# A change to a kernel

A Trainium2 kernel in Tile. Each change is traced through the code before it is run; then its result is given, and at the end why.

## The inputs

From the reference program:

~~~python
D_MODEL = 1024
BATCH = 1
SEQ = 256
DEPTH = 2
CONV_DIM = 512
CONV_WIDTH = 3
RET_HEADS = 4
RET_HEAD_DIM = 128
RET_DIM = RET_HEADS * RET_HEAD_DIM
GLA_HEADS = 4
GLA_KEY_HEAD_DIM = 64
GLA_VAL_HEAD_DIM = 128
GLA_KEY_DIM = GLA_HEADS * GLA_KEY_HEAD_DIM
GLA_VAL_DIM = GLA_HEADS * GLA_VAL_HEAD_DIM
GLA_GATE_RANK = 16
GLA_GATE_TAU = 16.0
N_BRANCHES = 3
CHUNK = 64
D_FF = (((8 * D_MODEL + 2) // 3 + 255) // 256) * 256
ROPE_BASE = 10000.0
EPS = 1e-6
IN_COLS = 3 * CONV_DIM + 4 * RET_DIM + 2 * GLA_KEY_DIM + 2 * GLA_VAL_DIM + GLA_GATE_RANK + N_BRANCHES * D_MODEL
GRID_W = 64
CTX_LEN = 256
CONV_K = 31
MLSTM_HEADS = 4
MLSTM_DIM = 1024
MLSTM_HEAD_DIM = MLSTM_DIM // MLSTM_HEADS
MLSTM_CHUNK = 64
M_INIT = -1e30
ATTN_HEADS = 8
ATTN_KV_HEADS = 2
ATTN_GROUP = ATTN_HEADS // ATTN_KV_HEADS
ATTN_HEAD_DIM = 64
ATTN_DIM = ATTN_HEADS * ATTN_HEAD_DIM
KV_DIM = ATTN_KV_HEADS * ATTN_HEAD_DIM
Q_BLOCK = 128
ROPE_THETA = 10000.0
D_FF_2 = 2816
FFN_CONV_K = 3
N_BRANCH = 3
def setup_inputs(seed=0):
    out = dict(first_inputs(seed))
    for name, value in second_inputs(seed + 1).items():
        if name != "x":
            out[name + "_2"] = value
    return out
def setup_inputs(seed=0):
    import zlib
    import numpy as np
    out = dict(_drawn_inputs(seed))
    spreads = {}
    factors = {'ada_b_2': 4.141,
     'norm1_w_2': 8.0,
     'norm2_w_2': 8.0,
     'branch_gate_b_2': 8.0,
     'conv_dw_b_2': 8.0,
     'conv_ln_w_2': 8.0,
     'conv_ln_b_2': 8.0,
     'mlstm_norm_w_2': 8.0,
     'q_norm_w_2': 8.0,
     'k_norm_w_2': 8.0,
     'ffn_conv_b_2': 8.0}
    for name, (base, spread) in spreads.items():
        noise = np.random.default_rng([zlib.crc32(name.encode()), seed]).standard_normal(out[name].shape)
        drawn = base * np.exp(spread * noise) if base else spread * noise
        out[name] = jnp.asarray(drawn.astype(out[name].dtype))
    for name, factor in factors.items():
        out[name] = (out[name] * factor).astype(out[name].dtype)
    return out
~~~

## The kernel

This version passes the check below. Parts that the changes do not touch are left out, as marked.

~~~python
import math
from contextlib import ExitStack
import numpy as np
import concourse.bass as bass
from concourse import mybir
F32 = mybir.dt.float32
F32R = mybir.dt.float32r
I32 = mybir.dt.int32
U8 = mybir.dt.uint8
AF = mybir.ActivationFunctionType
ALU = mybir.AluOpType
AX = mybir.AxisListType
# ... lines 13 to 21 left out
def _bits(value, width, count):
    from fractions import Fraction
    parts, rest = [], Fraction(value)
    for _ in range(count):
        if rest == 0:
            parts.append(0.0)
# ... lines 28 to 31 left out
        parts.append(float(part))
        rest -= part
    return parts
def _two_pi():
    from fractions import Fraction
    return 2 * Fraction(31415926535897932384626433832795028841971693993751058209749445923, 10**64)
class Vectors:
    def __init__(self):
        self.at, self.cols, self.n = {}, [], 0
    def add(self, name, a):
        a = np.asarray(a)
        if a.ndim == 1:
            a = a.reshape(-1, 128)
        self.at[name] = (self.n, a.shape[0])
        self.n += a.shape[0]
        self.cols.append(a)
    def array(self):
        return np.ascontiguousarray(np.concatenate(self.cols, 0).T)
# ... lines 50 to 52 left out
    def add(self, *spec):
        if spec not in self.at:
            self.at[spec] = self.off
            self.specs.append(spec)
            self.off += 128 * spec[3] * spec[5]
            assert self.off <= self.total
        return self.at[spec]
# ... lines 60 to 65 left out
            w = inputs[name][l, r0 : r0 + 128 * kt, c0 : c0 + width]
            out[at : at + n].reshape(128, kt, width)[:] = w.reshape(kt, 128, width).transpose(1, 0, 2)
            at += n
        return out
class Kern:
# ... lines 71 to 78 stand in the diff
        self.stream, self.ada_stream = stream, ada_stream
        self.taps = taps or {}
        self.parts = parts
        self.uid = 0
# ... lines 83 to 92 stand in the diff
        return f"{s}{self.uid}"
    def u(self, name, dt=F32, n=512):
        if name in self.TEMPS:
            t = self.p_t.tile([128, 512], dt, tag="t", name=self.nm(name))
        else:
# ... lines 98 to 111 left out
    def sm(self, name, n=16):
        return self.p_s.tile([128, 16], F32, tag="s", name=self.nm(name))[:, 0:n]
    def mm(self, name):
        return self.p_ps.tile([128, 512], F32, tag="mm", name=self.nm(name))
    def aux(self, name):
        return self.p_aux.tile([128, 512], F32, tag="aux", name=self.nm(name))
    def pv(self, name):
        return self.p_pv.tile([128, 512], F32, tag="pv", name=self.nm(name))
# ... lines 120 to 122 left out
    def cols(self, name):
        at, n = self.vec.at[name]
        return self.vecs[:, at : at + n]
# ... lines 126 to 128 left out
    def load(self, at, n, stream="stream"):
        with self.tc.high_priority(offset=self.PRE_DMA):
            raw = self.p_w.tile([128, 1024], F32, tag="raw", name=self.nm("raw"), bufs=self.RAW)[:, 0:n]
            self.nc.sync.dma_start(raw, self.d[stream][at : at + 128 * n].rearrange("(p n) -> p n", p=128))
        return raw
    def halve(self, raw, n):
        nc = self.nc
        with self.tc.high_priority(offset=self.PRE_SPLIT):
            hi = self.p_w.tile([128, 1024], F32R, tag="whi", name=self.nm("whi"))[:, 0:n]
            lo = self.p_w.tile([128, 1024], F32R, tag="wlo", name=self.nm("wlo"))[:, 0:n]
            nc.scalar.activation(hi, raw, AF.Copy)
            nc.vector.tensor_tensor(out=lo, in0=raw, in1=hi.bitcast(F32), op=ALU.subtract)
        return hi, lo
    def chunk(self, name, l, r0, kt, c0, width):
        n = kt * width
        raw = self.load(self.stream.add(name, l, r0, kt, c0, width), n)
        return [t.rearrange("p (k c) -> p k c", k=kt) for t in self.halve(raw, n)]
    def mmT(self, out, w, xh, xl, cs=slice(0, 128), first=True, last=True):
        wh, wl = w
        kt = len(xh)
        mm = self.nc.tensor.matmul
        for k in range(kt):
            mm(out, wh[:, k, cs], xh[k], start=first and k == 0, stop=False)
# ... lines 152 to 155 left out
    def mmK(self, out, w, xh, xl, first=True, last=True):
        wh, wl = w
        kt = len(xh)
        mm = self.nc.tensor.matmul
        for k in range(kt):
            mm(out, xh[k], wh[:, k, :], start=first and k == 0, stop=False)
# ... lines 162 to 174 left out
    def squares(self, srcs):
        nc = self.nc
        sqs = []
        for j, s in enumerate(srcs):
# ... lines 179 to 187 left out
    def rs_cols(self, parts, mean_ones):
        nc = self.nc
        V = nc.vector
        ps = self.aux("st")
        for i, p in enumerate(parts):
            for tt in range(2):
                nc.tensor.matmul(ps[:, 2 * tt : 2 * tt + 2], p[:, tt * 128 : (tt + 1) * 128], mean_ones, start=i + tt == 0, stop=i == len(parts) - 1 and tt == 1)
        return self.rs_diags(ps[:, 0:4:2], 1.0)
    def rs_diags(self, x, scale):
# ... lines 197 to 200 left out
        for _ in range(3):
            for tt in range(2):
                c = slice(tt, tt + 1)
# ... lines 204 to 206 left out
        for tt in range(2):
            V.tensor_scalar(dg[tt], self.ident, y[:, tt : tt + 1], None, ALU.mult)
        return dg
    def spread(self, dg):
        ps = self.aux("rsb")
        for t in range(2):
            self.nc.tensor.matmul(ps[:, t * 128 : (t + 1) * 128], self.ones, dg[t], start=True, stop=True)
        return ps[:, 0:256]
    def setup(self, es):
        tc, nc, d = self.tc, self.nc, self.d
        MS = bass.MemoryType
# ... lines 218 to 224 stand in the diff
        self.p_g = es.enter_context(tc.tile_pool(name="pg", bufs=6))
        pool = lambda n, b: es.enter_context(tc.tile_pool(name=n, bufs=b))
        self.p_k = pool("pk", 1)
        self.p_v = pool("pv", 6)
        self.p_kc = pool("pkc", 4)
# ... lines 230 to 232 left out
        self.p_ps = es.enter_context(tc.tile_pool(name="pps", bufs=3, space=MS.PSUM))
        self.p_aux = es.enter_context(tc.tile_pool(name="paux", bufs=3, space=MS.PSUM))
        self.p_pv = es.enter_context(tc.tile_pool(name="ppv", bufs=2, space=MS.PSUM))
# ... lines 236 to 239 left out
        with tc.high_priority(offset=5000):
# ... lines 241 to 243 left out
        self.mats = c.tile([128, 128], F32, name="mats")
        nc.scalar.dma_start(self.mats, d["ident"])
        self.ident = self.mats
        self.one256 = c.tile([128, 256], F32, name="one256")
        nc.gpsimd.memset(self.one256, 1.0)
# ... lines 249 to 258 stand in the diff
        c2 = self.c2.rearrange("p (s k) -> p k s", s=2)
# ... lines 260 to 304 stand in the diff
        self.gmask = self.p_g2.tile([128, 8, 128], U8, tag="Am", name=self.nm("Am"))
        self.a2 = kc()[0:16].rearrange("p (l c) -> p l c", l=2)
        cs = kc()
        self.cos1, self.sin1 = cs[:, 0:256], cs[:, 256:512]
    def b1_masks(self):
# ... lines 310 to 318 left out
    def b1_tables(self):
        nc, d = self.nc, self.d
        pi_ = self.u("posi", I32, n=256)
        nc.scalar.dma_start(pi_, d["positions"].to_broadcast([128, 256]))
# ... lines 323 to 372 left out
    def b1_norm(self, wname):
        A, V = self.nc.scalar, self.nc.vector
        st = {}
        hl = [(self.u("xh", F32R), self.u("xl", F32R)) for _ in range(4)]
        with self.tc.high_priority(offset=self.PRE_NORM):
            for j, (hi, lo) in enumerate(hl):
# ... lines 379 to 391 stand in the diff
            dg = self.rs_cols(parts, self.m1024)
        xw = []
        for j in range(4):
            t = self.u("xw")
# ... lines 396 to 398 left out
        yield from self.until(now + self.T2)
        hl = [(self.hu("hh"), self.hu("hl")) for _ in range(4)]
        with self.tc.high_priority(offset=self.PRE_NORM):
            rs = self.spread(dg)
            st["rs"] = self.u("rsc", n=256)
            A.activation(st["rs"], rs, AF.Copy)
            for j in range(4):
                v3 = xw[j].rearrange("p (a t) -> p a t", a=2)
                V.tensor_tensor(out=v3, in0=rs[:, None, :].to_broadcast([128, 2, 256]), in1=v3, op=ALU.mult)
                A.activation(hl[j][0], xw[j], AF.Copy)
            for j in range(4):
                V.tensor_tensor(out=hl[j][1], in0=xw[j], in1=hl[j][0].bitcast(F32), op=ALU.subtract)
        st["HL"] = self.pairs(hl)
        yield
    def scaled(self, out, ps, st, by=1.0):
        rs = st["rs"][:, None, :].to_broadcast([128, 2, 256])
        v3 = lambda t: t.rearrange("p (a t) -> p a t", a=2)
        self.nc.vector.scalar_tensor_tensor(v3(out), v3(ps), by, rs, ALU.mult, ALU.mult)
    def b1_post(self, wname, proj):
# ... lines 418 to 420 left out
        def pairs():
            for j in range(4):
                ps = proj(j)
                t = self.gu("mo")
                with self.tc.high_priority(offset=self.PRE_NORM):
# ... lines 426 to 429 left out
        parts = self.squares(pairs())
        with self.tc.high_priority(offset=self.PRE_NORM):
            dg = self.rs_cols(parts, self.m1024)
        with self.tc.high_priority(offset=self.PRE_NORM):
            rs = self.spread(dg)
        mult = lambda j: V.tensor_tensor(out=ms[j], in0=rs[:, None, :].to_broadcast([128, 2, 256]), in1=ms[j], op=ALU.mult)
        add = lambda e, j: e.tensor_tensor(out=self.x_pair(j), in0=ms[j], in1=self.x_pair(j), op=ALU.add)
        with self.tc.high_priority(offset=self.PRE_NORM):
# ... lines 438 to 445 left out
    def hl(self, src, name, scale=None):
        nc = self.nc
        hi, lo = self.u(name + "h", F32R), self.u(name + "l", F32R)
        if scale is None:
            nc.scalar.activation(hi, src, AF.Copy)
            nc.vector.tensor_tensor(out=lo, in0=src, in1=hi.bitcast(F32), op=ALU.subtract)
        else:
            nc.scalar.activation(hi, src, AF.Copy, scale=scale)
            nc.vector.scalar_tensor_tensor(lo, src, scale, hi.bitcast(F32), ALU.mult, ALU.subtract)
        return hi, lo
    def b1_pairT(self, l, c0, H, L, name="w_in"):
        ps = self.mm("pj")
        if name in ("w_out", "w_out_2"):
            ws = [self.chunk(name, l, 0, 8, c0 + a * 128, 128) for a in range(2)]
            for k in (slice(0, 6), slice(6, 8)):
                for a, (wh, wl) in enumerate(ws):
                    self.mmT(ps[:, a * 256 : a * 256 + 256], (wh[:, k], wl[:, k]), H[k], L[k], first=k.start + a == 0, last=k.stop + a == 9)
                self.tick()
            return ps
        for a in range(2):
            w = self.chunk(name, l, 0, 8, c0 + a * 128, 128)
            self.mmT(ps[:, a * 256 : a * 256 + 256], w, H, L)
            self.tick()
            if "ffn" in name:
                self.ada_beat()
        return ps
    def b1_tok(self, l, c0, H, L, name="w_in"):
        ps = self.mm("pk")
        for s in range(2):
            w = self.chunk(name, l, s * 512, 4, c0, 256)
            for tt in range(2):
                sl = slice(tt * 128, tt * 128 + 128)
                self.mmK(ps[:, tt * 256 : tt * 256 + 256], w, [h[:, sl] for h in H[4 * s : 4 * s + 4]], [h[:, sl] for h in L[4 * s : 4 * s + 4]], first=s == 0 and tt == 0, last=s == 1 and tt == 1)
            self.tick()
        return ps
    def down(self, l, j, H, L, name):
        ps = self.mm("dn")
        for r, kt in ((0, 8), (8, 8), (16, 6)):
            for a in range(2):
                w = self.chunk(name, l, r * 128, kt, (2 * j + a) * 128, 128)
# ... lines 486 to 493 stand in the diff
        t = self.u(name)
        nc.scalar.activation(t, ps, AF.Tanh, scale=0.5)
        nc.vector.scalar_tensor_tensor(t, t, 1.0, ps, ALU.add, ALU.mult)
        return t
    def b1_layer(self, l, ahead):
# ... lines 499 to 502 left out
        H, L, st = self.b1_norm(f"norm_mix_pre{l}")
# ... lines 504 to 507 left out
        self.mmT(pa[0:16, 0:256], w, H, L, cs=slice(0, 16))
        self.tick()
        pq = self.b1_pairT(l, GQ, H, L)
        pk = self.b1_pairT(l, GK, H, L)
        self.drain("norm")
        H, L = st["HL"]
        gla = {"q": self.u("gq"), "k": self.u("gk")}
        ga = self.u("ga", n=256)
        V.tensor_tensor(out=ga[0:16], in0=pa[0:16, 0:256], in1=st["rs"][0:16], op=ALU.mult)
        self.later("gla", self.gla_decay(l, ga, gla))
        self.scaled(gla["q"], pq, st, 0.125)
        self.scaled(gla["k"], pk, st)
        self.later("gla", self.gla_scores(gla))
# ... lines 521 to 529 left out
        for nm, c0 in (("q", RQ), ("k", RK)):
            for g in range(2):
                ps = self.b1_pairT(l, c0 + 256 * g, H, L)
                p3 = ps.rearrange("p (a t) -> p a t", a=2)
                t1, t2 = self.u("r1"), self.u("r2")
                bc = lambda t, lo=0, hi=128: t[lo:hi, None, :].to_broadcast([hi - lo, 2, 256])
                v = lambda t, lo=0, hi=128: t[lo:hi].rearrange("p (a t) -> p a t", a=2)
                V.tensor_tensor(out=v(t1), in0=p3, in1=bc(self.cos1), op=ALU.mult)
                V.tensor_tensor(out=v(t2, 0, 64), in0=p3[64:128], in1=bc(self.sin1, 64, 128), op=ALU.mult)
                V.tensor_tensor(out=v(t2, 64, 128), in0=p3[0:64], in1=bc(self.sin1, 0, 64), op=ALU.mult)
# ... lines 540 to 548 left out
        self.later("ret", self.ret_scores(rot, gla))
        sgr = [self.silu_gate(self.b1_pairT(l, RG + 256 * g, H, L)) for g in range(2)]
        self.later("ret", self.ret_out(l, gla, rv, sgr, yB))
        sgg = [self.silu_gate(self.b1_pairT(l, GR + 256 * g, H, L)) for g in range(2)]
        self.later("gla", self.gla_out(l, gla, gv, sgg, yC))
        yA = []
        for g in range(2):
            ps = self.b1_pairT(l, CU + 256 * g, H, L)
            cu = self.u("cu")
            A.activation(cu, ps, AF.Copy)
            ps = self.b1_pairT(l, CC + 256 * g, H, L)
# ... lines 560 to 569 left out
            ps = self.b1_pairT(l, CB + 256 * g, H, L)
            V.tensor_tensor(out=y, in0=ps, in1=y, op=ALU.mult)
            yA.append(self.hl(y, "ya"))
        macc = [None] * 4
        def gates(b, j):
            ps = self.b1_pairT(l, GT + 1024 * b + 256 * j, H, L)
# ... lines 576 to 578 left out
        def branch(b, j, y, gt):
# ... lines 580 to 584 left out
            for a in range(2):
                self.mmT(ps[:, a * 256 : a * 256 + 256], (wh, wl), xh, xl, cs=slice(a * 128, a * 128 + 128))
# ... lines 587 to 594 left out
        self.drain("ret")
# ... lines 596 to 600 left out
        self.drain("gla")
        mh, ml = [], []
        for j in range(4):
# ... lines 604 to 606 left out
            hi, lo = self.u("mgh", F32R), self.u("mgl", F32R)
            A.activation(hi, macc[j], AF.Copy, scale=0.5)
            V.scalar_tensor_tensor(lo, macc[j], 0.5, hi.bitcast(F32), ALU.mult, ALU.subtract)
            for a in range(2):
                mh.append(hi[:, a * 256 : a * 256 + 256])
                ml.append(lo[:, a * 256 : a * 256 + 256])
        self.b1_post(f"norm_mix_post{l}", lambda j: self.b1_pairT(l, 256 * j, mh, ml, "w_out"))
# ... lines 614 to 631 stand in the diff
            hi, lo = self.hl(s, "f", 0.5)
# ... lines 633 to 641 stand in the diff
    def gla_decay(self, l, ga, gla):
        nc = self.nc
        V, A, T = nc.vector, nc.scalar, nc.tensor
        a2 = self.a2[:, l]
        pl = self.aux("gl")
# ... lines 647 to 649 left out
        for a in range(2):
            sl = slice(a * 256, a * 256 + 256)
            A.activation(ab[:, sl], pl[:, sl], AF.Abs, bias=self.col(f"gla_b{l}", a))
            V.tensor_scalar(mn[:, sl], pl[:, sl], self.col(f"gla_b{l}", a), 0.0, ALU.add, ALU.min)
# ... lines 654 to 657 left out
        for a in range(2):
            sl = slice(a * 256, a * 256 + 256)
            V.tensor_tensor_scan(cum[:, sl], self.one256, mn[:, sl], 0.0, ALU.mult, ALU.add)
        gla["cum"] = cum
        yield
    def gla_scores(self, gla):
        nc = self.nc
        V, A, G, T = nc.vector, nc.scalar, nc.gpsimd, nc.tensor
        gq, gk, cum = gla["q"], gla["k"], gla["cum"]
        S = [self.u("S0"), self.u("S1")]
        S01 = self.u("S01")
        gla["S"], gla["S01"] = S, S01
        lv = [None, 64, 32, 16, 8, 4, 2, 1, 128]
        for i, h in enumerate(lv):
            if h is None:
                q, k = gq, gk
            else:
# ... lines 675 to 678 left out
                V.tensor_tensor(out=e4, in0=c4, in1=c4[:, :, h - 1 : h].to_broadcast([128, 2 * n, 2 * h]), op=ALU.subtract)
# ... lines 680 to 686 left out
            if h == 128:
                for par in range(2):
                    ps = self.pv("gs")
                    pr = slice(64 * par, 64 * par + 64)
# ... lines 691 to 693 left out
            else:
                for par in range(2):
                    ps = self.pv("gs")
                    pr = slice(64 * par, 64 * par + 64)
# ... lines 698 to 701 left out
                    for jt in range(2):
                        dst = S[jt].rearrange("p (a b t) -> p a b t", a=2, b=2)[:, :, par, :]
                        src = ps[:, jt * 256 : jt * 256 + 256].rearrange("p (a t) -> p a t", a=2)
                        if h is None:
                            V.tensor_tensor(out=dst, in0=src, in1=self.ident[:, None, :].to_broadcast([128, 2, 128]), op=ALU.mult)
                        else:
                            V.copy_predicated(dst, self.gmask[:, i, None, :].to_broadcast([128, 2, 128]), src)
            yield
    def gn_finish(self, o_tok, wname, sg, center, name, res):
# ... lines 711 to 713 left out
        for tt in range(2):
# ... lines 715 to 717 left out
            if center:
                mu = self.sm("mu", 4)
                V.tensor_reduce(mu, o3, AX.X, ALU.add)
                V.tensor_scalar(mu, mu, 1.0 / 128, None, ALU.mult)
                V.tensor_tensor(out=c3, in0=o3, in1=mu[:, :, None].to_broadcast([128, 4, 128]), op=ALU.subtract)
# ... lines 723 to 727 left out
            V.tensor_reduce(v, sq.rearrange("p (h v) -> p h v", h=4), AX.X, ALU.add)
# ... lines 729 to 731 left out
            V.tensor_tensor(out=c3, in0=c3, in1=y[:, :, None].to_broadcast([128, 4, 128]), op=ALU.mult)
# ... lines 733 to 735 left out
        for g in range(2):
            ps = self.aux("ot")
            for a in range(2):
                for tt in range(2):
                    T.transpose(ps[:, a * 256 + tt * 128 : a * 256 + tt * 128 + 128], on[tt][:, (2 * g + a) * 128 : (2 * g + a) * 128 + 128], self.ident)
            t = self.u("yt")
            V.tensor_tensor(out=t, in0=ps, in1=sg[g], op=ALU.mult)
            hi, lo = self.u(name + "h", F32R), self.u(name + "l", F32R)
            for a in range(2):
                sl = slice(a * 256, a * 256 + 256)
                w = self.col(wname, 2 * g + a)
                A.activation(hi[:, sl], t[:, sl], AF.Copy, scale=w)
                V.scalar_tensor_tensor(lo[:, sl], t[:, sl], w, hi[:, sl].bitcast(F32), ALU.mult, ALU.subtract)
            res.append((hi, lo))
            yield
    def ret_scores(self, rot, st):
        nc = self.nc
        V, T = nc.vector, nc.tensor
        st["P"] = []
        for h in range(4):
# ... lines 756 to 764 left out
            st["P"].append(p)
            yield
    def ret_out(self, l, st, rv, sgr, out):
        T = self.nc.tensor
        P = st["P"]
        o = [self.pv("ro"), self.pv("ro")]
# ... lines 771 to 779 left out
        yield from self.gn_finish(o, f"ret_gn_w{l}", sgr, True, "yb", out)
    def gla_out(self, l, st, gv, sgg, out):
        T = self.nc.tensor
        S, S01 = st["S"], st["S01"]
        o = [self.pv("go"), self.pv("go")]
# ... lines 785 to 795 left out
        yield from self.gn_finish(o, f"gla_gn_w{l}", sgg, False, "yc", out)
    def tick(self):
        self.now += 1
        for lane in self.lanes.values():
# ... lines 800 to 805 left out
    def drain(self, lane):
        for g in self.lanes[lane]:
            for _ in g:
                self.now += 1
        self.lanes[lane] = []
    def until(self, now):
        while self.now < now:
            yield
    def later(self, lane, g):
        self.lanes[lane].append(g)
# ... lines 816 to 845 left out
        self.hw = k("hw", 124)
        V.tensor_scalar(self.hw, self.cols(f"conv_dw_w{l}"), 0.5, None, ALU.mult)
        self.hn = k("hn", 8)
        V.tensor_scalar(self.hn, self.cols(f"mlstm_norm{l}"), 0.5, None, ALU.mult)
        wr = k("wr", 128)
# ... lines 851 to 855 left out
    def b2_norm(self, key, l, i, s):
# ... lines 857 to 871 left out
        hl = [(self.hu("hh"), self.hu("hl")) for _ in range(4)]
        sh = 0 if i == 0 else 24
        b = lambda k: self.mods[:, l, sh + k, s : s + 1]
        for j in range(4):
            v3 = xw[j].rearrange("p (a t) -> p a t", a=2)
            V.tensor_tensor(out=v3, in0=rs[:, None, :].to_broadcast([128, 2, 256]), in1=v3, op=ALU.mult)
            for a in range(2):
                sl = slice(a * 256, a * 256 + 256)
                A.activation(hl[j][0][:, sl], xw[j][:, sl], AF.Identity, bias=b(2 * j + a))
        for j in range(4):
            for a in range(2):
                sl = slice(a * 256, a * 256 + 256)
# ... lines 884 to 886 left out
    def b2_pairT(self, l, c0, H, L, name="w_in_2"):
        if len(H) == 8:
            return self.b1_pairT(l, c0, H, L, name)
        ps = self.mm("pj")
# ... lines 891 to 898 left out
        H, L = [], []
        for hi, lo in hl:
# ... lines 901 to 904 left out
    def conv_tail(self, l, z, out):
# ... lines 906 to 908 left out
        for g in range(2):
            d0, d1 = self.u("dw"), self.u("dv")
            for a in range(2):
                i = 2 * g + a
                sl = slice(a * 256, a * 256 + 256)
# ... lines 914 to 939 left out
        parts = []
# ... lines 941 to 948 left out
        for g in range(2):
            t = dw[g]
            V.tensor_tensor(out=v3(t), in0=v3(t), in1=b3(rs), op=ALU.mult)
            for a in range(2):
                sl = slice(a * 256, a * 256 + 256)
                A.activation(t[:, sl], t[:, sl], AF.Identity, scale=self.col(f"conv_ln_w{l}", 2 * g + a), bias=self.col(f"conv_ln_b{l}", 2 * g + a))
            th = self.u("ct")
# ... lines 956 to 959 left out
    def conv_branch(self, l, H, L, out):
        nc = self.nc
        zs = []
        for g in range(2):
            ps = self.b2_pairT(l, 512 + 256 * g, H, L)
            th = self.u("cg")
# ... lines 966 to 1001 left out
    def attn_keys(self, l, s, H, L):
# ... lines 1003 to 1005 left out
        ps = self.b2_tok(l, c0 + 512, H, L)
# ... lines 1007 to 1018 left out
        def turn(now):
            yield from self.until(now + 6)
            pt = self.aux("kt")
            for h in range(2):
                for t in range(2):
                    T.transpose(pt[:, h * 256 + t * 128 : h * 256 + t * 128 + 128], kd[:, (t * 2 + h) * 128 : (t * 2 + h) * 128 + 128], self.ident)
            A.activation(kT, pt, AF.Copy)
            yield
        self.later("attn", turn(self.now))
        return kT, vt
    def attn_queries(self, l, s, H, L):
# ... lines 1030 to 1033 left out
        def turn(g, q, now):
            yield from self.until(now + 7)
            pt = self.aux("qt")
            for t in range(2):
                for i in range(2):
                    T.transpose(pt[:, (t * 2 + i) * 128 : (t * 2 + i) * 128 + 128], q[:, t * 256 + i * 128 : t * 256 + i * 128 + 128], self.ident)
            for t in range(2):
                A.activation(qT[t][:, g * 256 : g * 256 + 256], pt[:, t * 256 : t * 256 + 256], AF.Copy)
            yield
# ... lines 1043 to 1055 left out
    def attention(self, qT, kv, out):
# ... lines 1057 to 1059 left out
        for i2 in range(2):
            hi, lo = self.u("ath", F32R), self.u("atl", F32R)
            for i in (2 * i2, 2 * i2 + 1):
                c = i // 2
                pT = [[self.u("pT") for _ in kv] for _ in range(2)]
                def turn(r, t, p, dg):
                    pt = self.aux("pt")
                    for k in range(nk):
                        T.matmul(pt[:, k * 128 : k * 128 + 128], p[:, k * 128 : k * 128 + 128], dg, start=True, stop=True)
                    for b in range(len(kv)):
                        A.activation(pT[r][b].rearrange("p (k s t) -> p k s t", k=2, s=2)[:, :, t, :], pt[:, b * 256 : b * 256 + 256].rearrange("p (k t) -> p k t", k=2), AF.Copy)
# ... lines 1071 to 1097 left out
                sl = slice((i % 2) * 256, (i % 2) * 256 + 256)
# ... lines 1099 to 1101 left out
    def soon(self):
        return self.tc.high_priority(offset=self.PRE_SPLIT)
    def dgt(self):
        return self.p_s.tile([128, 128], F32, tag="dg", name=self.nm("dg"), bufs=4)
    def mlstm_gates(self, l, s, H, L, need_rows):
        w = self.chunk("w_in_2", l, 0, 8, 1024 + 3072 + 1024, 16)
        pg = self.aux("mg")
# ... lines 1109 to 1112 left out
        cols = self.p_g2.tile([128, 144], F32, tag="gc", name=self.nm("gc"))
        Am = self.p_g2.tile([128, 256], F32, tag="Am", name=self.nm("Am"))[0:36]
        self.later("mlstm", self.mlstm_gate_rows(s, pre, cols, Am, need_rows))
        return cols, Am
    def mlstm_gate_rows(self, s, pre, cols, Am, need_rows):
# ... lines 1118 to 1154 left out
        pt = self.aux("gt")
# ... lines 1156 to 1166 left out
        ps = self.b2_pairT(l, 2048 + h * 256, H, L)
        k = self.p_kc.tile([128, 512], F32, tag="kc", name=self.nm("kc")) if s else self.u("mk")
        A.activation(k, ps, AF.Copy, scale=1.0 / 16)
        ps = self.b2_tok(l, 3072 + h * 256, H, L)
# ... lines 1171 to 1176 left out
        ps = self.b2_pairT(l, 1024 + h * 256, H, L)
        q = self.u("mq")
        nc.vector.tensor_copy(q, ps)
        ps = self.b2_pairT(l, 4096 + h * 256, H, L)
        og = self.u("mo")
        nc.scalar.activation(og, ps, AF.Tanh, scale=0.5)
        return q, og
    def mlstm_scan(self, h, q, og, own, rows, other, out):
# ... lines 1185 to 1187 left out
        for dr in range(2):
            r = dr * 32 + h
            T.matmul(pb[:, dr * 256 : dr * 256 + 256], self.ident[0:36, r : r + 1].to_broadcast([36, 128]), rows, start=True, stop=True)
# ... lines 1191 to 1194 left out
        for k, v, cols in sets:
            diag = cols is own[2]
# ... lines 1197 to 1201 left out
            for dr in range(2):
                p = self.bu("mp")
                P[-1].append(p)
                for j in range(2):
                    aj = cols[:, j * 36 + dr * 32 + h : j * 36 + dr * 32 + h + 1]
# ... lines 1207 to 1211 left out
                    b = slice(j * 128, j * 128 + 128)
                    pd = p[:, at + j * 128 : at + j * 128 + 128]
                    V.tensor_tensor(out=pd, in0=src[:, b], in1=self.cmask[:, dr], op=ALU.add)
                    if j == dr:
                        o = slice((1 - j) * 128, (1 - j) * 128 + 128)
# ... lines 1217 to 1227 left out
        for t in range(2):
            sc = self.sm("md", 8)
            pv = [self.pv("pv"), self.pv("pv")]
            for dr in range(2):
                todo = []
                for x, (k, v, cols) in enumerate(sets):
                    for j in range(2):
                        if cols is own[2] and ((dr == 0 and j > t) or (dr == 1 and j < t)):
                            continue
                        todo.append((P[x][dr][:, j * 256 + t * 128 : j * 256 + t * 128 + 128], v[:, j, 0:257]))
                for q_, (a, b) in enumerate(todo):
                    T.matmul(pv[dr][:, 0:257], a, b, start=q_ == 0, stop=q_ == len(todo) - 1)
                with self.soon():
                    den = pv[dr][:, 256:257]
# ... lines 1242 to 1246 left out
            with self.soon():
                V.reciprocal(sc[:, 4:6], sc[:, 2:4])
                A.activation(hh, pv[0][:, 0:256], AF.Copy, scale=sc[:, 4:5])
                V.scalar_tensor_tensor(hh, pv[1][:, 0:256], sc[:, 5:6], hh, ALU.mult, ALU.add)
# ... lines 1251 to 1253 left out
        with self.soon():
# ... lines 1255 to 1257 left out
        ps = self.aux("mt")
# ... lines 1259 to 1262 left out
        hi, lo = self.u("myh", F32R), self.u("myl", F32R)
        for i in range(2):
            sl = slice(i * 256, i * 256 + 256)
            w = self.hn[:, 2 * h + i : 2 * h + i + 1]
            A.activation(hi[:, sl], og[:, sl], AF.Copy, scale=w)
            V.scalar_tensor_tensor(lo[:, sl], og[:, sl], w, hi[:, sl].bitcast(F32), ALU.mult, ALU.subtract)
        out.append((hi, lo))
    def gu(self, name):
        return self.p_g.tile([128, 512], F32, tag="g", name=self.nm(name))
    def b2_ctx_last(self, l, H, L, ahead):
        cols, _ = self.mlstm_gates(l, 1, H, L, False)
        c = self.ctx
        c["attn"] = self.attn_keys(l, 1, H, L)
        c["mlstm"] = []
        for h in range(4):
            if h == 2:
                ahead()
            c["mlstm"].append((*self.mlstm_kv(l, 1, h, H, L), cols))
    def b2_mixer(self, l, s, H, L, ahead):
# ... lines 1282 to 1287 left out
        if s:
            c["mlstm"] = []
        def head(h):
# ... lines 1291 to 1293 left out
            if s:
                c["mlstm"].append(own)
            self.later("mlstm", self.mlstm_scan(h, q, og, own, rows, None if s else c["mlstm"][h], ym))
        macc = [None] * 4
        def gate(b, j):
            ps = self.b2_pairT(l, GT + 1024 * b + 256 * j, H, L)
            g = self.gu("gt")
            for a in range(2):
                sl = slice(a * 256, a * 256 + 256)
                k = 2 * j + a
                A.activation(g[:, sl], ps[:, sl], AF.Tanh, scale=0.5, bias=self.hb[:, 8 * b + k : 8 * b + k + 1])
            return g
        def branch(j, y, name, g):
# ... lines 1307 to 1310 left out
            else:
                (V if "attn" in name else G).tensor_tensor(out=macc[j], in0=macc[j], in1=g, op=ALU.add)
# ... lines 1313 to 1317 left out
        if s:
            c["attn"] = kv
        self.later("attn", self.attention(qT, [kv] if s else [c["attn"], kv], yatt))
        def merge(b, lane, y, name, last=False):
            gs = [gate(b, j) for j in range(2)]
            self.drain(lane)
            out = []
            for j in range(4):
# ... lines 1326 to 1328 left out
                if last:
                    hi, lo = self.u("mgh", F32R), self.u("mgl", F32R)
                    A.activation(hi, macc[j], AF.Copy, scale=0.5)
                    V.scalar_tensor_tensor(lo, macc[j], 0.5, hi.bitcast(F32), ALU.mult, ALU.subtract)
                    out.append((hi, lo))
            return out
        merge(1, "mlstm", ym, "w_mlstm_out_2")
        merge(0, "conv", yconv, "w_conv_out_2")
        MH = merge(2, "attn", yatt, "w_attn_out_2", True)
# ... lines 1338 to 1341 left out
    def b2_residual(self, l, s, j, ps, gi):
        for a in range(2):
            k = 2 * j + a
            x = self.xc[:, k, s * 256 : s * 256 + 256]
            self.nc.vector.scalar_tensor_tensor(x, ps[:, a * 256 : a * 256 + 256], self.mods[:, l, gi + k, s : s + 1], x, ALU.mult, ALU.add)
    def b2_ffn(self, l, s, H, L, ahead):
        nc = self.nc
        V, A, G = nc.vector, nc.scalar, nc.gpsimd
        act = []
        for j in range(11):
            c = []
            for f in (2 * j, 22 + 2 * j):
                ps = self.b2_pairT(l, 128 * f, H, L, "ffn_w_up_2")
                t, e = self.u("fc"), self.u("fc")
                for a in range(2):
                    w = lambda i: self.col(f"ffn_conv_w{l}", i * 44 + f + a)
                    p = ps[:, a * 256 : a * 256 + 256]
# ... lines 1359 to 1361 left out
                    A.activation(e[:, a * 256 : a * 256 + 255], p[:, 1:256], AF.Copy, scale=w(2))
                    G.tensor_tensor(out=o[:, 0:255], in0=e[:, a * 256 : a * 256 + 255], in1=o[:, 0:255], op=ALU.add)
                c.append(t)
            th = self.u("ft")
            A.activation(th, c[1], AF.Tanh, scale=0.5)
# ... lines 1367 to 1382 stand in the diff
        def ahead(*a):
            return lambda: self.later("norm", self.b2_norm(*a))
        def normed(key):
# ... lines 1386 to 1392 stand in the diff
            self.b2_start()
        self.b2_mixer(0, 1, *normed("c"), ahead("x", 0, 0, 0))
        self.b2_mixer(0, 0, *normed("x"), ahead("c", 0, 1, 1))
        self.tap("b2mix0", self.xc)
# ... lines 1397 to 1404 left out
    def run(self, es):
        tc, nc = self.tc, self.nc
        self.setup(es)
        with tc.high_priority(offset=5000):
            self.ada_prep()
        for l in range(2):
            for nm in ("ret_gn_w", "gla_gn_w"):
                c = self.cols(f"{nm}{l}")
                nc.vector.tensor_scalar(c, c, 0.5, None, ALU.mult)
        if "b1" in self.parts:
            self.b1_setup()
            for l in range(2):
                self.b1_layer(l, self.b2_start if l and "b2" in self.parts else lambda: None)
        if "b2" in self.parts:
            self.b2()
        else:
            nc.sync.dma_start(self.d["outT"].rearrange("(k p) t -> p k t", p=128), self.xc[:, :, 0:256])
def vectors(i):
# ... lines 1423 to 1429 left out
    for l in range(2):
# ... lines 1431 to 1434 left out
        v.add(f"ada_b{l}", i["ada_b_2"][l])
# ... lines 1436 to 1450 left out
def constants():
    c = {"ident": np.eye(128, dtype=np.float32)}
# ... lines 1453 to 1460 left out
    for i, h in enumerate([None, 64, 32, 16, 8, 4, 2, 1]):
# ... lines 1462 to 1477 left out
W1 = ["w_in", "w_branch_a", "w_branch_b", "w_branch_c", "w_out", "w_ffn_gate", "w_ffn_up", "w_ffn_down"]
W2 = ["w_in_2", "w_conv_out_2", "w_mlstm_out_2", "w_attn_out_2", "w_out_2", "ffn_w_up_2", "ffn_w_down_2"]
def build(inputs, taps=None, parts=("b1", "b2")):
# ... lines 1481 to 1484 left out
    names = (W1 if "b1" in parts else []) + (W2 if "b2" in parts else [])
    stream = Stream(sum(i[n].size for n in names))
    ada = Stream(i["ada_w_2"].size if "b2" in parts else 0)
# ... lines 1488 to 1498 left out
    d["stream"] = nc.dram_tensor("stream", [stream.total], F32, kind="ExternalInput").ap()
    if ada.total:
        d["ada_stream"] = nc.dram_tensor("ada_stream", [ada.total], F32, kind="ExternalInput").ap()
# ... lines 1502 to 1505 left out
    with tile.TileContext(nc) as tc:
        with ExitStack() as es:
            Kern(tc, d, vec, stream, ada, tp, parts).run(es)
    arrays["stream"] = stream.array(i)
    if ada.total:
        arrays["ada_stream"] = ada.array(i)
    return nc, arrays
def kernel(**inputs):
    from concourse.bass_utils import run_bass_kernel_spmd
# ... lines 1515 to 1517 left out
~~~

## The check

Each version is built for the chip and then run in the instruction-level simulator with its race detector on. The run must end, and the outputs must be finite and agree with the reference within bounds. A version can fail by a data race, a semaphore race, a deadlock, NaN or inf, wrong values, a read of memory that it has not written, or a refusal by the build. The simulator fills memory that was never written with NaN and refuses most reads of bytes that still belong to an earlier tile. Tile gives a tile its slot at its first write; tiles of one tag take their slots in the order in which the code first writes them, while other ready work may be reordered; a deadlock over slots is found when the kernel is built.

## Change 1, to the kernel above

~~~diff
--- before.py
+++ after.py
@@ -71,8 +71,8 @@
     TEMPS = set(
         "acc sq xw r2 mn ab E ql kl on yt cu cy ang kk k1 x1 gm ga fc ft dp lns ct cg qn kd pT pr pre lf F m nA mh adr fc s1".split()
     )
-    ADA = 5
-    T1, T2 = 2, 3
+    ADA = 4
+    T1, T2 = 2, 4
     RAW = 4
     def __init__(self, tc, d, vec, stream, ada_stream, taps=None, parts=("b1", "b2")):
         self.tc, self.nc, self.d, self.vec = tc, tc.nc, d, vec
@@ -83,10 +83,9 @@
         self.halves = {}
         self.norms = {}
         self.now = 0
-        self.lanes = {"norm": [], "ret": [], "gla": [], "conv": [], "attn": [], "mlstm": [], "ada": []}
-        self.ada_left = [12, 12]
+        self.lanes = {"norm": [], "ret": [], "gla": [], "conv": [], "attn": [], "mlstm": []}
         self.ada_run = self.ada_steps()
-        self.ada_open = False
+        self.ada_done, self.ada_goal = 0, int("b2" in parts)
         self.beats = 0
     def nm(self, s):
         self.uid += 1
@@ -218,7 +217,7 @@
         self.PRE_DMA, self.PRE_SPLIT, self.PRE_NORM = 600, 150, 300
         self.p_c = es.enter_context(tc.tile_pool(name="pc", bufs=1))
         self.p_w = es.enter_context(tc.tile_pool(name="pw", bufs=3))
-        self.p_s = es.enter_context(tc.tile_pool(name="psm", bufs=16))
+        self.p_s = es.enter_context(tc.tile_pool(name="psm", bufs=14))
         self.p_h = es.enter_context(tc.tile_pool(name="ph", bufs=12))
         self.p_u = es.enter_context(tc.tile_pool(name="pu", bufs=22))
         self.p_t = es.enter_context(tc.tile_pool(name="pt", bufs=7))
@@ -249,10 +248,10 @@
         self.ones = self.one256[:, 0:128]
         self.m1024 = c.tile([128, 2], F32, name="m1024")
         nc.gpsimd.memset(self.m1024, 1.0 / 1024)
-        self.modc = c.tile([128, 8, 32], F32, name="modc")
+        self.modc = c.tile([128, 8, 46], F32, name="modc")
         nc.gpsimd.memset(self.modc, 0.0)
-        self.pick = c.tile([128, 2], F32, name="pick")
-        nc.vector.tensor_reduce(self.pick, self.ident.rearrange("p (j r) -> p r j", j=4)[:, 0:2], AX.X, ALU.add)
+        self.pick = c.tile([128, 16], F32, name="pick")
+        nc.vector.tensor_reduce(self.pick, self.ident.rearrange("p (j r) -> p r j", j=4)[:, 0:16], AX.X, ALU.add)
         self.mods = c.tile([128, 2, 48, 2], F32, name="mods")
     def ada_prep(self):
         nc = self.nc
@@ -260,45 +259,40 @@
         th = self.sm("cth", 16).rearrange("p (k s) -> p k s", s=2)
         nc.scalar.activation(th, c2, AF.Tanh, scale=0.5)
         nc.vector.scalar_tensor_tensor(th, th, 1.0, c2, ALU.add, ALU.mult)
-        nc.vector.tensor_scalar(self.modc[:, :, 0:2], th, 0.5, None, ALU.mult)
+        nc.vector.tensor_scalar(self.modc[:, :, 14:16], th, 0.5, None, ALU.mult)
     def ada_steps(self):
         nc = self.nc
-        def turn(l, g, ps):
+        for ph in range(4):
+            l, g0, ng = ph // 2, ph % 2 * 8, 8 - ph % 2 * 4
+            ps = self.pv("ada")
+            for i in range(ng):
+                for q in range(2):
+                    raws = [self.load(self.ada_stream.add("ada_w_2", l, (2 * q + r) * 256, 2, (g0 + i) * 512, 512), 1024, "ada_stream") for r in range(2)]
+                    for k in range(4):
+                        x = self.modc[:, 4 * q + k, 14 - 2 * i : 46 - 2 * i]
+                        nc.tensor.matmul(ps[32 * k : 32 * k + 32], x, raws[k // 2][:, (k % 2) * 512 : (k % 2) * 512 + 512], start=i + q == 0, stop=i == ng - 1 and q == 1)
+                    if i < ng - 1 or q == 0:
+                        yield
             row = self.u("adr")
             nc.scalar.activation(row, ps, AF.Copy)
-            yield from self.until(self.now + 2)
+            yield
             pt = self.aux("adt")
             for n in range(4):
-                nc.tensor.matmul(pt[:, 2 * n : 2 * n + 2], row[:, n * 128 : n * 128 + 128], self.pick, start=True, stop=True)
-            b = self.cols(f"ada_b{l}")[:, 4 * g : 4 * g + 4]
-            p3 = pt[:, 0:8].rearrange("p (n s) -> p n s", s=2)
-            nc.vector.tensor_tensor(out=self.mods[:, l, 4 * g : 4 * g + 4], in0=p3, in1=b[:, :, None].to_broadcast([128, 4, 2]), op=ALU.add)
-            self.ada_left[l] -= 1
+                nc.tensor.matmul(pt[:, 16 * n : 16 * n + 2 * ng], row[:, n * 128 : n * 128 + 128], self.pick[:, 0 : 2 * ng], start=True, stop=True)
+            b = self.cols(f"ada_b{l}")[:, 4 * g0 : 4 * (g0 + ng)].rearrange("p (g n) -> p g n", n=4)
+            out = self.mods[:, l, 4 * g0 : 4 * (g0 + ng)].rearrange("p (g n) s -> p g n s", n=4)
+            p4 = pt[:, 0:64].rearrange("p (n g s) -> p g n s", n=4, s=2)[:, 0:ng]
+            nc.vector.tensor_tensor(out=out, in0=p4, in1=b[:, :, :, None].to_broadcast([128, ng, 4, 2]), op=ALU.add)
+            self.ada_done = ph + 1
             yield
-        for i in range(24):
-            l, g = divmod(i, 12)
-            ps = self.pv("ada")
-            for q in range(2):
-                raws = [self.load(self.ada_stream.add("ada_w_2", l, (2 * q + r) * 256, 2, g * 512, 512), 1024, "ada_stream") for r in range(2)]
-                for k in range(4):
-                    nc.tensor.matmul(ps[32 * k : 32 * k + 32], self.modc[:, 4 * q + k, :], raws[k // 2][:, (k % 2) * 512 : (k % 2) * 512 + 512], start=q == 0, stop=q == 1)
-                self.ada_open = q == 0
-                if q:
-                    self.later("ada", turn(l, g, ps))
-                yield
     def ada_beat(self):
         self.beats += 1
-        if "b2" in self.parts and self.beats % self.ADA == 0 and self.ada_left[1]:
-            next(self.ada_run, None)
-    def ada_close(self):
-        if self.ada_open:
+        if self.beats % self.ADA == 0 and self.ada_done < self.ada_goal:
             next(self.ada_run)
-        self.drain("ada")
-    def ada_until(self, l):
-        self.ada_close()
-        while self.ada_left[l]:
+    def ada_end(self):
+        while self.ada_done < self.ada_goal:
             next(self.ada_run)
-            self.ada_close()
+        self.ada_goal = min(self.ada_goal + 1, 4)
     def b1_setup(self):
         kc = lambda: self.p_kc.tile([128, 512], F32, tag="kc", name=self.nm("kc"))
         self.rmask = [kc(), kc()]
@@ -379,13 +373,18 @@
                 for a in range(2):
                     sl, k = slice(a * 256, a * 256 + 256), 2 * j + a
                     A.activation(hi[:, sl], self.xc[:, k, 0:256], AF.Copy, scale=self.col(wname, k))
+        with self.soon():
+            for j, (hi, lo) in enumerate(hl):
+                for a in range(2):
+                    sl, k = slice(a * 256, a * 256 + 256), 2 * j + a
                     V.scalar_tensor_tensor(lo[:, sl], self.xc[:, k, 0:256], self.col(wname, k), hi[:, sl].bitcast(F32), ALU.mult, ALU.subtract)
         self.later("norm", self.b1_norm_rest(wname, st))
         return (*self.pairs(hl), st)
     def b1_norm_rest(self, wname, st):
         A, V = self.nc.scalar, self.nc.vector
         now = self.now
-        with self.tc.high_priority(offset=self.PRE_NORM):
+        yield from self.until(now + 1)
+        with self.soon():
             parts = self.squares([self.x_pair(j) for j in range(4)])
         yield from self.until(now + self.T1)
         with self.tc.high_priority(offset=self.PRE_NORM):
@@ -486,8 +485,6 @@
                 self.mmT(ps[:, a * 256 : a * 256 + 256], w, H[r : r + kt], L[r : r + kt], first=r + a == 0, last=r == 16 and a == 1)
                 self.tick()
                 self.ada_beat()
-        if j == 3:
-            self.ada_close()
         return ps
     def silu_gate(self, ps, name="sg"):
         nc = self.nc
@@ -614,18 +611,17 @@
         self.tap(f"b1mix{l}", self.xc)
         H, L, st = self.b1_norm(f"norm_ffn_pre{l}")
         ah, al = [], []
+        first = [self.b1_pairT(l, 256 * j, H, L, n) for j, n in ((0, "w_ffn_gate"), (0, "w_ffn_up"), (1, "w_ffn_gate"))]
+        self.drain("norm")
+        H, L = st["HL"]
         for j in range(B1_FF // 2):
-            pg = self.b1_pairT(l, 256 * j, H, L, "w_ffn_gate")
-            pu = self.b1_pairT(l, 256 * j, H, L, "w_ffn_up") if j == 0 else None
-            if j == 0:
-                self.drain("norm")
-                H, L = st["HL"]
+            pg = first[2 * j] if j < 2 else self.b1_pairT(l, 256 * j, H, L, "w_ffn_gate")
+            if j < 2:
                 t = self.u("s2")
                 self.scaled(t, pg, st)
                 pg = t
             s = self.silu_gate(pg, "s1")
-            if j:
-                pu = self.b1_pairT(l, 256 * j, H, L, "w_ffn_up")
+            pu = self.b1_pairT(l, 256 * j, H, L, "w_ffn_up") if j else first[1]
             V.tensor_tensor(out=s, in0=pu, in1=s, op=ALU.mult)
             if j == 0:
                 self.scaled(s, s, st)
@@ -633,9 +629,13 @@
             for a in range(2):
                 ah.append(hi[:, a * 256 : a * 256 + 256])
                 al.append(lo[:, a * 256 : a * 256 + 256])
+        if l:
+            self.ada_end()
         ahead()
         def down(j):
             ps = self.down(l, j, ah, al, "w_ffn_down")
+            if j == 3 and l == 0:
+                self.ada_end()
             return ps
         self.b1_post(f"norm_ffn_post{l}", down)
         self.tap(f"b1ffn{l}", self.xc)
@@ -1367,16 +1367,19 @@
             G.tensor_tensor(out=c[0], in0=c[0], in1=c[1], op=ALU.mult)
             V.scalar_tensor_tensor(th, th, 1.0, c[0], ALU.add, ALU.mult)
             act.append(self.hl(th, "fa", 0.5))
+        if l == 0 and s == 0:
+            self.ada_end()
         ahead()
         H, L = self.pairs(act)
         for j in range(4):
             ps = self.down(l, j, H, L, "ffn_w_down_2")
+            if j == 3 and l == 0 and s:
+                self.ada_end()
             self.b2_residual(l, s, j, ps, 40)
             if l == 1:
                 nc.sync.dma_start(self.d["outT"][256 * j : 256 * j + 256].rearrange("(k p) t -> p k t", p=128), self.x_pair(j))
     def b2_start(self):
         self.b2_setup()
-        self.ada_until(0)
         self.b2_prep(0)
         self.later("norm", self.b2_norm("c", 0, 0, 1))
     def b2(self):
@@ -1386,7 +1389,6 @@
             self.drain("norm")
             return self.norms[key]
         def last():
-            self.ada_until(1)
             self.b2_prep(1)
             ahead("c", 1, 0, 1)()
         if "b1" not in self.parts:
~~~

### Trace

1. The hunks in order.
   - Constants: `ADA` 5→4, `T2` 3→4.
   - `__init__`: lane "ada", `ada_left` and `ada_open` go; `ada_done, ada_goal` come in, starting 0 and 1.
   - `setup`: pool `psm` 16→14 buffers; `modc` [128,8,46]; `pick` [128,16].
   - `ada_prep`: silu columns now at 14:16.
   - `ada_steps`: four phases, one `pv` PSUM tile each, plus `aux` tile, `adr`, `mods`; `ada_beat` and `ada_end` replace the close/until pair.
   - `b1_norm`, `b1_norm_rest`: priorities, one extra wait tick.
   - `down`: close removed.
   - `b1_layer`: three `mm` tiles up front, two `ada_end` calls.
   - `b2_ffn`, `b2_start`, `last`: `ada_end` calls replace `ada_until`.

2. Matmul indices in `ada_steps`. `x = self.modc[:, 4 * q + k, 14 - 2 * i : 46 - 2 * i]` is 32 wide: i=0 gives 14:46, i=3 gives 8:40, i=7 gives 0:32. The data columns 14:16 fall at output rows 2i, 2i+1 of each quadrant; the rest are zeros from the memset. Loads cover rows (2q+r)*256 with two 128-row slabs, so slab 4q+k meets modc slab 4q+k.

3. Does the accumulation keep earlier groups? `start=i + q == 0` is true once per quadrant k, on the first matmul there; later ones add zeros to other groups' rows. The Trainium skill's PSUM page says the clear covers the bank in the quadrants written, and the four k write four different quadrants. Sound while nobody else takes the bank.

4. The fold. `pick` becomes `[:, 0:16]` of [128,32,4] reduced over j, so pick[p,r]=1 where p mod 32 = r. Each n writes `pt[:, 16 * n : 16 * n + 2 * ng]`, disjoint columns with one matmul each, so a bank clear loses no data. For ng=4, `p4` takes g 0:4 of 8, exactly the columns written. Shapes of out, in0 and bias agree at [128,ng,4,2], with only one PSUM input. `ada_b{l}` has 48 columns and 4*(8+4)=48. Closed.

5. Does `b2_prep(0)` find `mods[:, 0]` filled? Layer 0's `down` at j=3 calls `ada_end`: done 1, goal 2. Layer 1 calls it before `ahead()`: done 2, goal 3. Phases 0 and 1 are l=0, groups 0..7 and 8..11. Complete. For l=1, context ffn finishes phase 2 at its j=3, and the x ffn finishes phase 3 before `ahead()`. Values are in time as the code order goes.

6. The three early tiles. `first` fills all three `mm` slots; no fourth `mm` tile is asked for before `self.scaled(t, pg, st)` at j=0. The ticks of the three products emit `st["rs"]` first, using `aux`. At j=0 gate and up are raw products and both are scaled; at j=1 only the gate is raw and `j < 2` scales it, while the up product uses the normalised H. Tile order is first[0], first[1], first[2], then j=1's up tile, which takes first[0]'s slot, free after its scaling. No cycle.

7. Norm timing. `until(now + 1)` then `until(now + T1)` and `until(now + T2)`; six ticks pass in the three products, enough to finish it. The lo halves are still written before `self.pairs(hl)` is used. Growth in SBUF: modc 448 bytes and pick 32 (after padding) per partition, partly repaid by psm. Small.

8. Slots of `p_pv`: `bufs=2`, and `pv` holds `ada` tiles as well as scan tiles. The old code finished an open group with `ada_close()` in `down` at j=3. When is an `ada` tile open now? Count the steps. A phase with ng=8 takes 16 load steps (the last one also issues the row copy) and one more for the fold: 17. With ng=4 it takes 9.

9. Layer 0: 11 pairs × 2 products × 2 beats = 44, plus 4×6=24 in `down`: 68 beats, 17 steps. Phase 0 ends exactly, and `ada_end` makes goal 2. Layer 1: the 44 ffn beats give 11 chances, phase 1 needs 9 and closes. `ada_end` before `ahead()` then only raises goal to 3.

10. Now layer 1's `down`, beats 113 to 136. `if self.beats % self.ADA == 0 and self.ada_done < self.ada_goal` is true at 116, 120, 124, 128, 132, 136, since 2 < 3. Six `next(self.ada_run)` calls start phase 2: `ps = self.pv("ada")` is written and 6 of 16 half groups are accumulated. Is it closed after? `if j == 3 and l == 0` excludes l=1, and the old close is removed. The tile stays open.

11. What follows before the next beat? Beats come only from `down` and from `b1_pairT` when `"ffn" in name`. `b2_mixer(0, 1, ...)` uses w_in_2 and other names without "ffn", so there is no beat in it. `merge(1, "mlstm", ...)` drains the scans there. Each scan does `pv = [self.pv("pv"), self.pv("pv")]`, with the ada tile owning one of two slots.

12. Can the scan run with one slot? `V.reciprocal(sc[:, 4:6], sc[:, 2:4])` precedes `A.activation(hh, pv[0][:, 0:256], AF.Copy, scale=sc[:, 4:5])`. Lines 1242 to 1245 are left out, but they stand in the `dr` loop beside `den = pv[dr][:, 256:257]`, and the reciprocal takes both directions' columns.

13. Could the remaining ada matmuls be moved ahead to free it? They are emitted in `b2_ffn(0, 1)`, with their `raw` tiles coming after ffn weight tiles in tag order (four slots). Those are freed through `whi`/`wlo`, which three slots limit, and whose ffn matmuls need H from the norm of `xc` after the mixer. The mixer's output needs the `mlstm` result. So ada's release waits for the ffn, the ffn for the scan, and the scan for ada's slot: a closed cycle.

14. Remaining holds: phase 2, were it reached, closes at context ffn j=3; phase 3 closes before `ahead()` and goal is capped at 4, so no further tile opens.

15. Weighing: the arithmetic of the packed phases holds and no wrong value is found. The `pv` slot cycle is independent of timing, since the six beats are fixed by code counts. The forecast is a deadlock over slots, found at build.

Verdict before the run: it deadlocks (chance of passing: 5 in 100).

### Result

The version deadlocked.

~~~text
DeadlockException: Deadlock detected!
Tile v2505_16598 (needed by I-16599, InstMemset from kernel.py::1172) is waiting for a slot of tag 'v' of pool 'pv' (bufs=6); all of that tag's slots are held by v1758_11867, v1804_12181, v1858_12525, v1912_12869, v2408_15941, v2448_16233.
Tile hw3658_24253 (needed by I-24254, InstTensorScalarPtr from kernel.py::847) is waiting for a slot of tag 'hw' of pool 'pk' (bufs=1); all of that tag's slots are held by hw1600_10807.
Tile hn3659_24255 (needed by I-24256, InstTensorScalarPtr from kernel.py::849) is waiting for a slot of tag 'hn' of pool 'pk' (bufs=1); all of that tag's slots are held by hn1601_10809.
Tile wr3660_24257 (needed by I-24258, InstTensorScalarPtr from kernel.py::852) is waiting for a slot of tag 'wr' of pool 'pk' (bufs=1); all of that tag's slots are held by wr1602_10811.
Tile Am3766_25057 (needed by I-25101, InstMemset from kernel.py::1132) is waiting for a slot of tag 'Am' of pool 'pg2' (bufs=2); all of that tag's slots are held by Am1736_11711, Am2387_15790.
Tile z2619_17328 (needed by I-17329, InstMemset from kernel.py::969) is waiting for a slot of tag 'z' of pool 'pz' (bufs=2); all of that tag's slots are held by z1966_13213, z1990_13371.
Tile pv1795_12119 (needed by I-12124, InstMatmult from kernel.py::1239) is waiting for a slot of tag 'pv' of pool 'ppv' (bufs=2); all of that tag's slots are held by ada1620_10946, pv1794_12118.
Tile pj1883_12684 (needed by I-12691, InstMatmult from kernel.py::150) is waiting for a slot of tag 'mm' of pool 'pps' (bufs=3); all of that tag's slots are held by pj1818_12265, pj1859_12528, pj1872_12609.
Tile whi1906_12824 (needed by I-12826, InstActivation from kernel.py::138) is waiting for a slot of tag 'whi' of pool 'pw' (bufs=3); all of that tag's slots are held by whi1885_12687, whi1892_12735, whi1898_12776.
[cut]
~~~

## Trying a fix

Step 10 found the fault: `ada1620_10946` is phase 2's tile, opened by layer 1's `down` beats, and `pv1794_12118` and the waiting `pv1795_12119` are the scan's pair. Goal 3 must wait until layer 1's last `down` beat. The printed list is cut.

~~~diff
--- before.py
+++ after.py
@@ -632,8 +632,9 @@
         if l:
             self.ada_end()
+            self.ada_goal = self.ada_done
         ahead()
         def down(j):
             ps = self.down(l, j, ah, al, "w_ffn_down")
-            if j == 3 and l == 0:
+            if j == 3:
                 self.ada_end()
             return ps
~~~

With goal and done both 2, layer 1's `down` opens no tile; its end sets goal 3 after beat 136. The context ffn's 68 beats then give 17 steps, exactly phase 2, before goal 4; phase 3 needs 9 of 11 chances. The risk is a second fault hidden behind the cut list, such as the 14 `psm` slots or the raw order in the context ffn. A pass is likely. Chance of passing: 82 in 100.

The patched version passed the check.

The patch cures the fault for the check; nothing ran on a chip. No second fault showed. That the context ffn comes directly after the two mixers is inferred from `ahead("c", 0, 1, 1)`; its call stands in left-out lines. It gives up the six phase 2 steps in layer 1's `down`. "Goal 3 must wait" is too strong: an open phase 2 could also be finished there, which was untried. Another place to mend is builds without "b2": layer 0's unguarded `ada_end()` lifts goal 0 to 1, so layer 1's beats ask the ada stream for weights.

## Why change 1 failed

Tile gives a slot at the first write and frees it after the last use. A tile left open across code that needs every slot of its tag therefore stops that code, if its own last use waits on that code. Before the change, each group of 512 columns had its own tile for its two steps, and `ada_close()` at `j == 3` in `down` finished an open group before the mixer began.

On a chip. The build stops while the instructions are being ordered, so no program exists and nothing reaches a chip.

The trace in hindsight. The forecast was right, and by the real cause: steps 10 and 11 decided it, and the message and the passing run bear them out. Two steps misplace the end of phase 2 in the failing version. Step 5 says "context ffn finishes phase 2 at its j=3" and step 14 "closes at context ffn j=3". After six steps 11 remain, and the 44 up-projection beats 137 to 180 give exactly 11, so it would close at beat 180, before `down`. In the patched version all 17 steps fall in the context ffn, and the phase ends at beat 204, in `down` at j=3. Step 12 leaned on left-out lines for the denominators; the held pv[0] agrees with it. Step 13 runs its cycle through the ffn weights; the message shows the jam already among mixer tiles.

To carry over. When work spread over steps keeps a tile open, count the steps done where code that needs every slot of its tag begins. Check that the tile has closed by then, or that its remaining uses do not wait on that code.
